# A change to a kernel

A Trainium2 kernel in raw Bass. Each change is traced through the code before it is run; then its result is given, and at the end why.

## The inputs

From the reference program:

~~~python
D_MODEL = 2048
BATCH = 1
SEQ = 256
DEPTH = 1
DEC_BATCH = 8
DEC_SEQ = 8
PAST_LEN = 2048
PAGE_SIZE = 128
A_WIDTH = D_MODEL // 4
A_GROUPS = 4
A_DIM = A_WIDTH // A_GROUPS
CHUNK = 128
B_WIDTH = D_MODEL // 2
B_HEAD_DIM = 64
B_HEADS = B_WIDTH // B_HEAD_DIM
M_WIDTH = D_MODEL // 4
M_HEADS = 4
M_HEAD_DIM = M_WIDTH // M_HEADS
N_MEM = 256
DILATIONS = ((128, 1), (512, 4), (2048, 16))
WINDOW_MAX = 2048
N_BUCKETS = 32
MAX_DISTANCE = 2048
N_GROUPS = 4
EXPERTS_PER_GROUP = 8
N_EXPERTS = N_GROUPS * EXPERTS_PER_GROUP
TOP_K = 2
EXPERT_FF = D_MODEL // 8
IN_COLS = 2 * A_WIDTH + 3 * B_WIDTH + M_WIDTH
EPS = 1e-6
kernel_name = "hybrid_gmlp_dilated_memory_hmoe_step"
_drawn_inputs = setup_inputs
def setup_inputs(seed: int = 0) -> dict:
    key = jax.random.key(seed)
    ks = jax.random.split(key, 32)
    f32 = jnp.float32
    def nrm(k, shape, scale=1.0):
        return jax.random.normal(k, shape, f32) * scale
    def gain(k, shape):
        return 1.0 + 0.01 * jax.random.normal(k, shape, f32)
    wb = min(WINDOW_MAX, PAST_LEN)
    dsc = D_MODEL ** -0.5
    return {
        "x_prompt": nrm(ks[0], (BATCH, SEQ, D_MODEL)),
        "x_sample": nrm(ks[1], (DEC_BATCH, DEC_SEQ, D_MODEL)),
        "mem_prompt": nrm(ks[2], (BATCH, N_MEM, D_MODEL)),
        "cache_win_k": nrm(ks[3], (DEPTH, DEC_BATCH, wb, B_HEADS, B_HEAD_DIM)),
        "cache_win_v": nrm(ks[4], (DEPTH, DEC_BATCH, wb, B_HEADS, B_HEAD_DIM)),
        "cache_mem_k": nrm(ks[5], (DEPTH, DEC_BATCH, N_MEM, M_HEADS, M_HEAD_DIM)),
        "cache_mem_v": nrm(ks[6], (DEPTH, DEC_BATCH, N_MEM, M_HEADS, M_HEAD_DIM)),
        "rel_bias": nrm(ks[7], (N_BUCKETS, B_HEADS), 0.2),
        "g_mix": gain(ks[8], (DEPTH, D_MODEL)),
        "w_in": nrm(ks[9], (DEPTH, D_MODEL, IN_COLS), dsc),
        "g_av": gain(ks[10], (DEPTH, A_GROUPS, A_DIM)),
        "w_s": nrm(ks[11], (DEPTH, A_GROUPS, CHUNK, CHUNK), CHUNK ** -0.5),
        "b_s": nrm(ks[12], (DEPTH, A_GROUPS, CHUNK), 0.1),
        "g_qb": gain(ks[13], (DEPTH, B_HEAD_DIM)),
        "g_kb": gain(ks[14], (DEPTH, B_HEAD_DIM)),
        "g_qm": gain(ks[15], (DEPTH, M_HEAD_DIM)),
        "g_km": gain(ks[16], (DEPTH, M_HEAD_DIM)),
        "g_mem": gain(ks[17], (DEPTH, D_MODEL)),
        "w_mem_kv": nrm(ks[18], (DEPTH, D_MODEL, 2 * M_WIDTH), dsc),
        "w_out": nrm(ks[19], (DEPTH, D_MODEL, D_MODEL), dsc),
        "g_ffn": gain(ks[20], (DEPTH, D_MODEL)),
        "w_router_group": nrm(ks[21], (DEPTH, D_MODEL, N_GROUPS), dsc),
        "w_router_expert": nrm(ks[22], (DEPTH, N_GROUPS, D_MODEL, EXPERTS_PER_GROUP), dsc),
        "w_gate": nrm(ks[23], (DEPTH, N_EXPERTS, D_MODEL, EXPERT_FF), dsc),
        "w_up": nrm(ks[24], (DEPTH, N_EXPERTS, D_MODEL, EXPERT_FF), dsc),
        "w_down": nrm(ks[25], (DEPTH, N_EXPERTS, EXPERT_FF, D_MODEL), EXPERT_FF ** -0.5),
    }
def setup_inputs(seed=0):
    import zlib
    import numpy as np
    out = dict(_drawn_inputs(seed))
    spreads = {}
    factors = {'g_mix': 3.21,
     'g_av': 4.063,
     'g_qb': 8.0,
     'g_kb': 5.852,
     'g_qm': 8.0,
     'g_km': 5.476,
     'g_mem': 5.628}
    for name, (base, spread) in spreads.items():
        noise = np.random.default_rng([zlib.crc32(name.encode()), seed]).standard_normal(out[name].shape)
        drawn = base * np.exp(spread * noise) if base else spread * noise
        out[name] = __import__('jax').numpy.asarray(drawn.astype(out[name].dtype))
    for name, factor in factors.items():
        out[name] = (out[name] * factor).astype(out[name].dtype)
    return out
~~~

## The kernel

This version passes the check below. Parts that the changes do not touch are left out, as marked.

~~~python
import math
from contextlib import ExitStack
import numpy as np
import concourse.bass as bass
from concourse import mybir
F32 = mybir.dt.float32
U32 = mybir.dt.uint32
I32 = mybir.dt.int32
ALU = mybir.AluOpType
ACT = mybir.ActivationFunctionType
X = mybir.AxisListType.X
ds = bass.ds
P = 128
D = 2048
KT = D // P
NPROMPT, NBATCH, NQ = 256, 8, 8
NSAMPLE = NBATCH * NQ
NT = NPROMPT + NSAMPLE
ROWS = [(0, 128), (128, 128), (256, 64)]
H, DH = 16, 64
HP = H // 2
G, DG = 4, 128
NMEM = 256
# ... lines 24 to 26 left out
COLS = 512
QTR = 4
K4 = KT // QTR
NCHUNK = 9
C_Q, C_K, C_QM, C_V, C_U, C_VA = 0, 2, 4, 5, 7, 8
KEYS_A, KEYS_B = 512, 768
KEYS = KEYS_A + KEYS_B
VT = KEYS // P
NKEY = KEYS + NSAMPLE
DIST0 = PAST + NQ - 1
# ... lines 37 to 44 stand in the diff
CST = {}
_at = 0
for _n, _w in (("ident", 128), ("flip", 128), ("ones", 128), ("ltri", 128), ("iota", 64), ("thr", 8), ("pairs", 12),
               ("gmix", 16), ("gmem", 16), ("bs", 4), ("bss", 4), ("wr", KT * 36), ("wst", 4 * 128), ("wsbd", 4 * 64),
# ... lines 49 to 53 left out
class Steps:
    def __init__(self, eng, sem):
        self.eng, self.sem, self.base, self.n = eng, sem, 0, 0
    def __call__(self, ins):
        self.n += 1
        ins.then_inc(self.sem, 1)
        self.eng.wait_ge(self.sem, self.base + self.n)
def hybrid_step(nc, x_rows, mem_rows, x_t, mem_t, w_proj, w_o, kc, vc, mkc, mvc, cst_d, gv_d, gffn_d,
                relb_d, onehot_d, w_gu, w_dn, empty_d, o_y, o_k, o_v, o_va, o_mk, o_mv,
                bias_d, n2_d, tab_d, y_d):
    with ExitStack() as ctx:
        def sb(name, shape, dt=F32):
            return ctx.enter_context(nc.sbuf_tensor(name, shape, dt))
        def sem(name):
            return ctx.enter_context(nc.semaphore(name))
# ... lines 69 to 73 left out
        ARENA = 49152
        arena = sb("arena", [P, ARENA])
        ps = ctx.enter_context(nc.psum_tensor("ps", [P, 8, 512], F32))
        def c(name, rows=P):
            a, w = CST[name]
            return cst[0:rows, a:a + w]
        def area(at, *dims):
            n = int(np.prod(dims))
            ap = arena[:, at:at + n]
            if len(dims) == 1:
                return ap
            names = "abcdef"[:len(dims)]
            return ap.rearrange(f"p ({' '.join(names)}) -> p {' '.join(names)}",
                                **{k: v for k, v in zip(names, dims)})
# ... lines 88 to 91 left out
        A_W, A_XT = 0, 8192
        A_Z = A_XT + KT * NT
        A_BP = A_Z + NCHUNK * 3 * COLS
        A_KV = A_BP + H * 256
        A_QT = A_KV + 2048
        A_KT = A_QT + HP * NT
        A_QMT = A_KT + HP * NT
        A_MKT = A_QMT + G * NT
        A_Y = A_MKT + G * NMEM
        A_BS = A_Y + KT * NT
        A_END = A_BS + 2176
        assert A_END <= ARENA, A_END
        wring = area(A_W, QTR, K4, COLS)
# ... lines 105 to 114 left out
        yT = area(A_Y, KT, NT)
        bias_s = area(A_BS, 2168)
        xst = area(A_QT, 2, D)
# ... lines 118 to 132 left out
        assert 2 * HP * KEYS <= A_Z + C_V * 3 * COLS
        mkb = area(0, 2, 16, NMEM)
        mvb = area(10240, 2, 4, 2, COLS)
        A_RB = A_Z + C_U * 3 * COLS
        sc_s = area(A_RB, NKEY)
        pt_s = area(A_RB + 1344, 11, P)
# ... lines 139 to 164 stand in the diff
        mi = area(R0 + 144, 3, 8).bitcast(U32)
        grp = area(R0 + 168, 3, 1)
        goh = area(R0 + 171, 3, 4)
        prod = area(R0 + 183, 3, 4, 8)
        esel = area(R0 + 279, 3, 8)
        top = area(R0 + 303, 3, 8)
        ti = area(R0 + 327, 3, 8).bitcast(U32)
        tif = area(R0 + 351, 3, 2)
# ... lines 173 to 179 stand in the diff
        base = area(R0 + 907, 32)
        ge4 = area(R0 + 939, 2, 3, 4)
        rankf = area(R0 + 963, 2, 3)
        basef = area(R0 + 969, 2, 3)
        fullf = area(R0 + 975, 2, 3)
        pick = area(R0 + 1035, 3, 32)
        slotf = area(R0 + 1131, 2, 3)
# ... lines 187 to 197 stand in the diff
        dst_cur = [idx[:, 22 + s:23 + s] for s in range(2)]
        s_cst, s_gv, s_relb = sem("s_cst"), sem("s_gv"), sem("s_relb")
        s_xst = [sem(f"s_xst{i}") for i in range(2)]
        s_xt, s_memt = sem("s_xt"), sem("s_memt")
        w_loaded = [sem(f"w_loaded{i}") for i in range(QTR)]
        w_used, gemm_done, z_ready = sem("w_used"), sem("gemm_done"), sem("z_ready")
        dv, ac, po = sem("dv"), sem("ac"), sem("po")
        pe_seen, pool_seen = sem("pe_seen"), sem("pool_seen")
        flip_mm, flip_used = sem("flip_mm"), sem("flip_used")
        dset, xt_scaled, sumsq, ms_ready, rs_ready = sem("dset"), sem("xt_scaled"), sem("sumsq"), sem("ms_ready"), sem("rs_ready")
        tab_mm, tab_cp, tab_out, bp_loaded, bs_loaded = sem("tab_mm"), sem("tab_cp"), sem("tab_out"), sem("bp_loaded"), sem("bs_loaded")
        normed, gelu_done, tr_done, tr_used = sem("normed"), sem("gelu_done"), sem("tr_done"), sem("tr_used")
        st_mem, st_k, st_v, st_va, st_y = (sem(n) for n in ("st_mem", "st_k", "st_v", "st_va", "st_y"))
        sc_read, sy_free, y_free, srec, route_d, route_e = (sem(n) for n in (
            "sc_read", "sy_free", "y_free", "srec", "route_d", "route_e"))
        sc_mm, mx_ready, exp_done, p_ready, pt_mm, pt_ready, pv_mm, y_used = (sem(n) for n in (
            "sc_mm", "mx_ready", "exp_done", "p_ready", "pt_mm", "pt_ready", "pv_mm", "y_used"))
        gate_mm, gated, gate_tr, gate_y = sem("gate_mm"), sem("gated"), sem("gate_tr"), sem("gate_y")
        pad_ready, mem_loaded, msc_mm, mmx, mexp, mpt_mm, mpt_ready, mpv_mm, m_masked, mfold_mm, my_ready = (sem(n) for n in (
            "pad_ready", "mem_loaded", "msc_mm", "mmx", "mexp", "mpt_mm", "mpt_ready", "mpv_mm", "m_masked", "mfold_mm", "my_ready"))
        k_loaded = [sem(f"k_loaded{i}") for i in range(3)]
        v_loaded, qpad_ready, s_mm, s_used, smx, sexp, spt_mm, spt_ready, spv_mm, s_masked, fold_mm, y_copied = (sem(n) for n in (
            "v_loaded", "qpad_ready", "s_mm", "s_used", "smx", "sexp", "spt_mm", "spt_ready", "spv_mm", "s_masked", "fold_mm", "y_copied"))
        wo_loaded = [sem(f"wo_loaded{i}") for i in range(QTR)]
        wo_used, wo_done, x_again, h_ready = sem("wo_used"), sem("wo_done"), sem("x_again"), sem("h_ready")
# ... lines 223 to 230 stand in the diff
        y_stored = [sem(f"y_stored{s}") for s in range(2)]
        back = [sem(f"back{t}") for t in range(3)]
        final, moe_dv, idx_cp = sem("final"), sem("moe_dv"), sem("idx_cp")
        NORM_X, NORM_MEM = 0, 3
        st_rs = stat[:, 8:16]
# ... lines 236 to 244 left out
        def _(sp):
            sp.dma_start(cst[:, :], cst_d).then_inc(s_cst, 16)
            sp.dma_start(memT, mem_t).then_inc(s_memt, 16)
            for q in range(QTR):
                sp.dma_start(wring[:, q], w_proj[0, q]).then_inc(w_loaded[q], 16)
            for n in range(2):
                sp.dma_start(xst[:, n], mem_rows[n * P:(n + 1) * P, :]).then_inc(s_xst[n], 16)
            sp.dma_start(xT, x_t).then_inc(s_xt, 16)
            sp.dma_start(gv[:, :], gv_d.partition_broadcast(P)).then_inc(s_gv, 16)
# ... lines 254 to 259 stand in the diff
            def next_chunk(ch, before):
                for q in range(QTR):
                    if q < QTR - 1:
                        sp.wait_ge(w_used, (ch - 1) * (QTR - 1) + q + 1)
                    else:
                        sp.wait_ge(gemm_done, before)
                    sp.dma_start(wring[:, q], w_proj[ds(ch, 1), q]).then_inc(w_loaded[q], 16)
            next_chunk(1, 2)
            with sp.Fori(2, NCHUNK + 2) as ch:
# ... lines 269 to 284 left out
            with sp.Fori(1, NBATCH) as b:
                for n, (kp, a, e) in enumerate(((kA, 0, 4096), (kB1, 4096, 8192), (kB2, 8192, 10240))):
                    sp.wait_ge(s_mm, (b - 1) * 3 + n + 1)
                    sp.dma_start(kp, kc[ds(b, 1), :, a:e]).then_inc(k_loaded[n], 16)
                sp.wait_ge(spv_mm, b)
                sp.dma_start(vbuf, vc[ds(b, 1)]).then_inc(v_loaded, 16)
            sp.wait_ge(s_mm, 3 * NBATCH)
            for q in range(QTR):
                sp.dma_start(wring[:, q], w_o[0, q]).then_inc(wo_loaded[q], 16)
            sp.wait_ge(fold_mm, NBATCH)
# ... lines 295 to 325 stand in the diff
            pe.wait_ge(s_relb, 32)
            for n in range(TABLE // 512):
# ... lines 328 to 341 stand in the diff
                        last.then_inc(w_used, 1)
            pe.wait_ge(xt_scaled, 1)
            for ch in range(2):
                chunk(3 * ch, memT, ROWS[:2], 16 * (ch + 1))
            pe.wait_ge(bp_loaded, 16)
            pe.wait_ge(tab_cp, TABLE // 512)
            for n in range(H // 2):
                if n >= 2:
                    pe.wait_ge(flip_used, n - 1)
                mm(ps[:, 6 + n % 2, :], c("flip"), bias_r[:, 2 * n:2 * n + 2, :], start=True, stop=True).then_inc(flip_mm, 1)
            pe.wait_ge(xt_scaled, 2)
            pe.wait_ge(z_ready, 4)
            with pe.Fori(0, NCHUNK // 2) as i:
                for s in range(2):
                    pe.wait_ge(z_ready, i * 6 + (4 + 3 * (s - 1)))
                    chunk(3 * s, xT, ROWS, i * 32 + 16 * (s + 3))
            pe.wait_ge(z_ready, 4 + 3 * (NCHUNK - 2))
# ... lines 359 to 529 left out
            with pe.Fori(1, NBATCH) as b:
# ... lines 531 to 535 left out
            fold(NBATCH + 1)
            pe.wait_ge(y_copied, NBATCH)
            def out_chunk(bank, load_value):
# ... lines 539 to 548 stand in the diff
                        last.then_inc(wo_used, 1)
            out_chunk(0, 16)
            out_chunk(3, 32)
            pe.wait_ge(h_ready, 3)
            out_chunk(0, 48)
            pe.wait_ge(h_ready, 6)
            out_chunk(3, 64)
            pe.wait_ge(h_ready, 12)
            for t, (r0, m) in enumerate(ROWS):
                pe.wait_ge(n2_ready, t + 1)
                for k4 in range(4):
# ... lines 560 to 562 left out
                    for k in range(4):
                        kt = k4 * 4 + k
# ... lines 565 to 576 left out
            for t in range(3):
                last = mm(ps[:, 3, 96:128], c("ones"), asum[:, t, :], start=t == 0, stop=t == 2)
            last.then_inc(ranks, 1)
            def turn_x(s, value):
                pe.wait_ge(gathered[s], value)
                pe.sem_inc(pe_seen, 1)
                for kt in range(KT):
                    last = tr(ps[:, 1 + kt // 8, (kt % 8) * 64:(kt % 8) * 64 + 64], xg[0:BLOCK, s, kt * 128:(kt + 1) * 128],
# ... lines 585 to 622 stand in the diff
                for t in range(2):
                    act.wait_ge(gemm_done, ch * 2 + t + 1)
                    nc.scalar.activation((mk, mv)[ch][:, t], ps[:, 3 * ch + t, :], ACT.Copy,
                                         scale=st_rs[:, NORM_MEM + t:NORM_MEM + t + 1]).then_inc(z_ready, 1)
# ... lines 627 to 634 stand in the diff
            out(NCHUNK - 1, 0, 4 + 3 * (NCHUNK - 1))
            act.wait_ge(z_ready, 4 + 3 * NCHUNK)
            act.wait_ge(po, 2)
            nc.scalar.activation(z[:, C_U:C_VA + 1], z[:, C_U:C_VA + 1], ACT.Gelu).then_inc(gelu_done, 1)
            act.wait_ge(tab_cp, TABLE // 512)
            dst = [(mkT[:, g, :], NMEM) for g in range(G)] + [(qT[:, n, :], NT) for n in range(HP)] \
                + [(kT[:, n, :], NT) for n in range(HP)] + [(qmT[:, g, :], NT) for g in range(G)]
            for n, (d, w) in enumerate(dst):
                act.wait_ge(tr_done, n + 1)
                copy(d, ps[:, 6 + n % 2, 0:w]).then_inc(tr_used, 1)
# ... lines 645 to 648 left out
            def memory_copy(r):
                act.wait_ge(mpt_mm, r + 1)
                copy(pt_m[:, r], ps[:, 7, 256 * r:256 * r + 256].rearrange("p (t n) -> p t n", t=2)).then_inc(mpt_ready, 1)
# ... lines 652 to 675 left out
            with act.Fori(0, NBATCH) as b:
                act.wait_ge(smx, b + 1)
                nc.scalar.activation(sc_s, sc_s, ACT.Exp, bias=st_m[:, 10:11], accum_out=st_l[:, 10:11]).then_inc(sexp, 1)
                for n in range(3):
                    act.wait_ge(spt_mm, b * 3 + n + 1)
                    if n < 2:
                        copy(pt_s[:, 4 * n:4 * n + 4], ps[:, 3 + n, :].rearrange("p (t n) -> p t n", t=4)).then_inc(spt_ready, 1)
                    else:
                        copy(pt_s[:, 8:10], ps[:, 5, 0:256].rearrange("p (t n) -> p t n", t=2))
                        copy(pt_s[0:64, 10], ps[0:64, 5, 256:384]).then_inc(spt_ready, 1)
            act.wait_ge(spv_mm, NBATCH)
            for t, (_, m) in enumerate(ROWS):
                act.wait_ge(h_ready, 10 + t)
                nc.scalar.activation(n2[0:m, t], hres[0:m, t], ACT.Square, accum_out=st_h[0:m, t:t + 1]).then_inc(sumsq, 1)
            for j in range(12):
                t, k4 = j // 4, j % 4
                r0, m = ROWS[t]
                act.wait_ge(n2_tr, j + 1)
                copy(n2T[:, 4 * k4:4 * k4 + 4, r0:r0 + m],
                     ps[:, j % 2, :].rearrange("p (k n) -> p k n", k=4)[:, :, 0:m]).then_inc(n2T_ready, 1)
# ... lines 696 to 714 stand in the diff
            V = nc.vector
            V.memset(stat[:, :], 1.0).then_inc(dset, 1)
            dve.wait_ge(s_cst, 16)
            dve.wait_ge(s_memt, 16)
            V.tensor_tensor(memT, memT, c("gmem").unsqueeze(2).to_broadcast([P, KT, NMEM]), ALU.mult).then_inc(xt_scaled, 1)
# ... lines 720 to 723 left out
            V.tensor_tensor(xT, xT, c("gmix").unsqueeze(2).to_broadcast([P, KT, NT]), ALU.mult).then_inc(xt_scaled, 1)
            dve.wait_ge(sumsq, 5)
            V.tensor_scalar(stat[:, 0:5], stat[:, 0:5], 1.0 / D, EPS, ALU.mult, ALU.add).then_inc(ms_ready, 1)
# ... lines 727 to 730 left out
            def norm(src, groups, e, gain, scratch, need):
                dve.wait_ge(z_ready, need)
# ... lines 733 to 738 left out
                for k in range(n):
                    v = src[:, k].rearrange("p (h e) -> p h e", e=e)
                    hh = COLS // e
# ... lines 742 to 744 left out
                for k in range(n):
                    v = src[:, k].rearrange("p (h e) -> p h e", e=e)
                    hh = COLS // e
# ... lines 748 to 844 left out
            def soften(b):
# ... lines 846 to 856 left out
                V.tensor_reduce(st_m[:, 10:11], sc_s, X, ALU.max, negate=True).then_inc(smx, 1)
                dve.wait_ge(sexp, b + 1)
                V.reciprocal(st_r[:, 10:11], st_l[:, 10:11]).then_inc(srec, 1)
            dve.sem_inc(s_masked, 1)
# ... lines 861 to 870 left out
                y_out(b - 1)
            dve.wait_ge(srec, NBATCH)
            dve.wait_ge(spv_mm, NBATCH)
# ... lines 874 to 891 stand in the diff
            dve.wait_ge(logits, 1)
            lg = ps[:, 2, 0:108].rearrange("p (t n) -> p t n", t=3)
            for t, m in ((slice(0, 2), P), (slice(2, 3), 64)):
# ... lines 895 to 901 left out
            iota = c("iota")
# ... lines 903 to 910 left out
            for k in range(2):
                link(V.tensor_tensor(moh[:, k], iota[:, 0:32].unsqueeze(1).to_broadcast([P, 3, 32]),
                                     eid[:, :, k:k + 1].to_broadcast([P, 3, 32]), ALU.is_equal))
            link(V.memset(moh[64:128, :, 2, :], 0.0))
            V.tensor_tensor(asum, moh[:, 0], moh[:, 1], ALU.add).then_inc(onehots, 1)
            V.tensor_tensor(dd, top[:, :, 1:2], top[:, :, 0:1], ALU.subtract).then_inc(route_d, 1)
            dve.wait_ge(route_e, 1)
            link(V.tensor_scalar(w1p, dd, 1.0, None, ALU.add))
            link(V.reciprocal(wk[:, 0], w1p))
# ... lines 920 to 928 stand in the diff
            for k in range(2):
                link(V.tensor_tensor(pick, moh[:, k], ps[:, 3, 0:96].rearrange("p (t e) -> p t e", t=3), ALU.mult))
                link(V.tensor_reduce(rankf[:, k], pick, X, ALU.add))
# ... lines 932 to 966 stand in the diff
                    last = V.scalar_tensor_tensor(hres[0:m, t], yg[0:m, k, t], wk[0:m, k, t], hres[0:m, t], ALU.mult, ALU.add)
                    if k == 0:
                        last.then_inc(moe_dv, 1)
# ... lines 970 to 972 left out
        def _(pool):
# ... lines 974 to 1016 left out
            pool.wait_ge(n2_stored, 48)
# ... lines 1018 to 1021 left out
            for half in range(2):
                pool.dma_start(idx_all[64 * half:64 * half + 64], tab_d.rearrange("(p n) f -> p n f", p=BLOCK)).then_inc(idx_in, 16)
            pool.wait_ge(idx_in, 32)
            for s in range(2):
                g.tensor_copy(row_cur[s], idx_all[0:BLOCK, s, 0:1]).then_inc(idx_cp, 1)
            g.tensor_scalar(idx_all[64:128, :, 1], idx_all[64:128, :, 1], 1.0, None, ALU.add).then_inc(idx_cp, 1)
# ... lines 1028 to 1054 stand in the diff
                    pool.dma_start(yg[0:m, k, t, :].rearrange("p (a n) -> p a n", a=2),
                                   y_d[2 * (k * NT + r0):2 * (k * NT + r0 + m), :].rearrange("(p a) n -> p a n", a=2)).then_inc(back[t], 16)
            for t, (r0, m) in enumerate(ROWS):
                pool.wait_ge(final, t + 1)
                pool.dma_start(o_y[r0:r0 + m, :], hres[0:m, t]).then_inc(st_y, 16)
# ... lines 1060 to 1066 left out
def constants():
# ... lines 1068 to 1077 left out
    c["iota"][:] = np.arange(64)
    h, q = np.divmod(np.arange(P), NQ)
    c["wmask"][:] = (h % 4)[:, None] == np.arange(256) // DH
    c["wsel"][:] = h[:, None] // 4 * NQ + q[:, None] == np.arange(32)
# ... lines 1082 to 1088 stand in the diff
def kernel(**inputs):
    import concourse.bacc as _bacc
    from concourse.bass_utils import run_bass_kernel_spmd as _run
    a = {k: np.asarray(v) for k, v in inputs.items()}
    onehot, c = constants()
    x = np.concatenate([a["x_prompt"].reshape(NPROMPT, D), a["x_sample"].reshape(NSAMPLE, D)])
    mem = a["mem_prompt"].reshape(NMEM, D)
# ... lines 1096 to 1102 left out
    w_o = np.stack([chunks(w_out[:, n * 512:(n + 1) * 512]) for n in range(4)])
# ... lines 1104 to 1106 left out
        return np.concatenate([late, early], axis=1)
# ... lines 1108 to 1129 left out
    w_gu = np.stack([a["w_gate"][0], a["w_up"][0]], axis=1).reshape(NEXP, 2, KT, P, FF).transpose(0, 3, 1, 2, 4)
    w_dn = a["w_down"][0].reshape(NEXP, 2, P, D).transpose(0, 2, 1, 3)
# ... lines 1132 to 1156 left out
~~~

## The check

Each version is built for the chip and then run in the instruction-level simulator with its race detector on. The run must end, and the outputs must be finite and agree with the reference within bounds. A version can fail by a data race, a semaphore race, a deadlock, NaN or inf, wrong values, a read of memory that it has not written, or a refusal by the build. The simulator fills memory that was never written with NaN and refuses most reads of bytes that still belong to an earlier tile. The race detector takes semaphore waits and drains, with what follows from them, as order. Queue order serves between TensorE's matmuls and transposes, except in the row-tile case below; on another engine it does not order a compute instruction's write after an earlier compute instruction's read, whatever the distance. It also counts as data races, when nothing orders them, two engines on one PSUM bank and 32-partition quadrant, reads included; two matmuls from different row tiles of one tiling mode into one bank and quadrant; and two Pool instructions in which different Q7 cores both read or both write the same 16 partitions, the cores being counted from each operand's start partition. A wait on an engine's compute instruction covers its earlier compute instructions. Most reads of SBUF or PSUM bytes last written under another tensor's name are refused, padding included.

## Change 1, to the kernel above

~~~diff
--- before.py
+++ after.py
@@ -37,8 +37,10 @@
 TABLE = 2560
 NEXP, NGRP, EPG, FF = 32, 4, 8, 256
 BLOCK = 64
-NBLK = (2 * NT - NEXP) // BLOCK + NEXP + 1
-NBLK += NBLK % 2
+UNROLL = 2
+NMORE = (2 * NT - 2) // BLOCK + 1
+NMORE += -NMORE % UNROLL
+NBLK = NEXP + NMORE
 NTAB = NBLK + 2
 S_WIN = DH ** -0.5
 S_MEM = DG ** -0.5
@@ -139,26 +141,29 @@
         qpad = area(A_RB + 1344 + 1408, HP * 144)
         y_s = area(A_RB + 3904, 256)
         assert 3904 + 256 <= 2 * 3 * COLS + 4096
-        A_H = A_RB + 512
+        EW = 2 * KT * FF + 2 * D
+        A_EW = [8192 + EW * s for s in range(UNROLL)]
+        wgu = [area(at, 2, KT, FF) for at in A_EW]
+        wdn = [area(at + 2 * KT * FF, 2, D) for at in A_EW]
+        A_H = 8192 + UNROLL * EW
         hres = area(A_H, 3, D)
-        n2 = area(10240, 3, D)
-        n2T = area(16384, KT, NT)
-        gff = area(21504, D)
-        wgu = area(0, 2, 2, KT, FF)
-        wdn = area(16384, 2, 2, D)
-        assert 24576 <= A_H and A_H + 3 * D <= A_KV
-        A_E = A_H + 3 * D
-        xg = area(A_E, 2, D)
-        xgT = area(A_E + 2 * D, KT, BLOCK)
-        E0 = A_E + 2 * D + KT * BLOCK
-        gu_sb = area(E0, FF)
-        sg = area(E0 + 256, 2, BLOCK)
-        actT = area(E0 + 384, 2, BLOCK)
-        y_sb = area(E0 + 512, 2, 1024)
-        eblk_i = area(E0 + 2560, NBLK).bitcast(I32)
-        cnt_i = area(E0 + 2624, 8).bitcast(I32)
-        idx_all = area(E0 + 2640, 2 * NTAB).bitcast(U32).rearrange("p (n f) -> p n f", f=2)
-        R0 = E0 + 2730
+        assert A_H + 3 * D <= A_Y
+        n2 = area(0, 3, D)
+        n2T = area(A_Y, KT, NT)
+        gff = area(A_BS, D)
+        xg = area(A_Y, 2, D)
+        xgT = area(A_Y + 2 * D, KT, BLOCK)
+        assert A_Y + 2 * D + KT * BLOCK <= A_BS
+        gu_sb = area(0, FF)
+        sg = area(256, 2, BLOCK)
+        actT = area(384, 2, BLOCK)
+        y_sb = area(512, 2, 1024)
+        A_I = A_BS + D
+        eblk_i = area(A_I, NBLK).bitcast(I32)
+        cnt_i = area(A_I + 64, 8).bitcast(I32)
+        idx_all = area(A_I + 72, 2 * NTAB).bitcast(U32).rearrange("p (n f) -> p n f", f=2)
+        assert A_I + 72 + 2 * NTAB <= ARENA
+        R0 = 3 * D
         g8 = area(R0, 3, 8)
         el = area(R0 + 24, 3, 32)
         mx = area(R0 + 120, 3, 8)
@@ -173,7 +178,7 @@
         eid = area(R0 + 357, 3, 2)
         moh = area(R0 + 363, 2, 3, 32)
         asum = area(R0 + 555, 3, 32)
-        cmp5 = area(R0 + 651, 32, 5)
+        cmp4 = area(R0 + 651, 32, 4)
         nb = area(R0 + 811, 32)
         zer = area(R0 + 843, 32)
         incl = area(R0 + 875, 32)
@@ -187,11 +192,11 @@
         dd = area(R0 + 1137, 3, 1)
         w1p = area(R0 + 1140, 3, 1)
         wk = area(R0 + 1143, 2, 3, 1)
-        cmpb = area(R0 + 1149, NBLK, 32)
-        ebf = area(R0 + 1149 + NBLK * 32, NBLK)
-        cntf = area(R0 + 1149 + NBLK * 33, 8)
-        assert R0 + 1149 + NBLK * 33 + 8 <= ARENA
-        yg = area(0, 2, 3, D)
+        cmpb = area(R0 + 1149, NMORE, 32)
+        ebf = area(R0 + 1149 + NMORE * 32, NMORE)
+        cntf = area(R0 + 1149 + NMORE * 33, 8)
+        assert R0 + 1149 + NMORE * 33 + 8 <= 8192
+        yg = area(8192, 2, 3, D)
         slot_u = idx[:, 0:6].rearrange("p (k t) -> p k t", k=2)
         pair_u = idx[:, 8:20].rearrange("p (k t f) -> p k t f", k=2, t=3)
         row_cur = [idx[0:BLOCK, 20 + s:21 + s] for s in range(2)]
@@ -223,8 +228,8 @@
         n2_ready, n2_tr, n2T_ready, logits, routed, n2_stored, tab_zero, slots_out, idx_in = (sem(n) for n in (
             "n2_ready", "n2_tr", "n2T_ready", "logits", "routed", "n2_stored", "tab_zero", "slots_out", "idx_in"))
         onehots, ranks = sem("onehots"), sem("ranks")
-        gu_loaded = [sem(f"gu_loaded{i}") for i in range(2)]
-        dn_loaded = [sem(f"dn_loaded{i}") for i in range(2)]
+        gu_loaded = [sem(f"gu_loaded{i}") for i in range(UNROLL)]
+        dn_loaded = [sem(f"dn_loaded{i}") for i in range(UNROLL)]
         gathered = [sem(f"gathered{s}") for s in range(2)]
         xg_tr, xgT_ready, gu_mm, gu_copied, at_mm, silu_done, act_ready, dn_mm, y_ready = (sem(n) for n in (
             "xg_tr", "xgT_ready", "gu_mm", "gu_copied", "at_mm", "silu_done", "act_ready", "dn_mm", "y_ready"))
@@ -254,6 +259,8 @@
             for n, (r0, m) in enumerate(ROWS):
                 sp.wait_ge(sumsq, n + 1)
                 sp.dma_start(xst[0:m, n % 2], x_rows[r0:r0 + m, :]).then_inc(s_xst[n % 2], 16)
+                if m < P:
+                    sp.dma_start(xst[m:2 * m, n % 2], x_rows[r0:r0 + m, :]).then_inc(s_xst[n % 2], 16)
             sp.wait_ge(tab_out, 16)
             sp.dma_start(bias_r, bass.AP(tensor=bias_d.tensor, offset=DIST0 - 255, ap=[[1, P], [TABLE, H], [1, 256]])
                          ).then_inc(bp_loaded, 16)
@@ -295,31 +302,30 @@
             sp.wait_ge(st_v, 48)
             for n, (r0, m) in enumerate(ROWS):
                 sp.dma_start(hres[0:m, n], x_rows[r0:r0 + m, :]).then_inc(x_again, 16)
-            with sp.Fori(1, 4) as ch:
+            sp.dma_start(gff, gffn_d.partition_broadcast(P)).then_inc(x_again, 16)
+            for ch in range(1, 4):
                 for q in range(QTR):
                     if q < QTR - 1:
                         sp.wait_ge(wo_used, (ch - 1) * (QTR - 1) + q + 1)
                     else:
                         sp.wait_ge(wo_done, ch * 3)
-                    sp.dma_start(wring[:, q], w_o[ds(ch, 1), q]).then_inc(wo_loaded[q], 16)
-            sp.dma_start(gff, gffn_d.partition_broadcast(P)).then_inc(x_again, 16)
+                    sp.dma_start(wring[:, q], w_o[ch, q]).then_inc(wo_loaded[q], 16)
+                    if q == 0 and ch <= UNROLL:
+                        sp.dma_start(wgu[ch - 1], w_gu[ch - 1]).then_inc(gu_loaded[ch - 1], 16)
+                    if q == 2 and ch <= UNROLL:
+                        sp.dma_start(wdn[ch - 1], w_dn[ch - 1]).then_inc(dn_loaded[ch - 1], 16)
             for n, (r0, m) in enumerate(ROWS):
                 sp.wait_ge(n2_ready, n + 1)
                 sp.dma_start(n2_d[r0:r0 + m, :], n2[0:m, n]).then_inc(n2_stored, 16)
             sp.wait_ge(routed, 1)
-            sp.wait_ge(n2_stored, 48)
-            pairs = sp.value_load(cnt_i[0:1, 0:1], min_val=1, max_val=NBLK // 2)
-            for s in range(2):
-                e = sp.value_load(eblk_i[0:1, s:s + 1], min_val=0, max_val=NEXP - 1)
-                sp.dma_start(wgu[:, s], w_gu[ds(e, 1)]).then_inc(gu_loaded[s], 16)
-                sp.dma_start(wdn[:, s], w_dn[ds(e, 1)]).then_inc(dn_loaded[s], 16)
-            with sp.Fori(1, pairs) as i:
-                for s in range(2):
-                    e = sp.value_load(eblk_i[0:1, ds(i * 2 + s, 1)], min_val=0, max_val=NEXP - 1)
-                    sp.wait_ge(gu_mm, i * 2 + (s - 1))
-                    sp.dma_start(wgu[:, s], w_gu[ds(e, 1)]).then_inc(gu_loaded[s], 16)
-                    sp.wait_ge(dn_mm, i * 2 + (s - 1))
-                    sp.dma_start(wdn[:, s], w_dn[ds(e, 1)]).then_inc(dn_loaded[s], 16)
+            steps = sp.value_load(cnt_i[0:1, 0:1], min_val=NEXP // UNROLL, max_val=NBLK // UNROLL)
+            with sp.Fori(1, steps) as i:
+                for s in range(UNROLL):
+                    e = sp.value_load(eblk_i[0:1, ds(i * UNROLL + s, 1)], min_val=0, max_val=NEXP - 1)
+                    sp.wait_ge(gu_mm, i * UNROLL + (s + 1 - UNROLL))
+                    sp.dma_start(wgu[s], w_gu[ds(e, 1)]).then_inc(gu_loaded[s], 16)
+                    sp.wait_ge(dn_mm, i * UNROLL + (s + 1 - UNROLL))
+                    sp.dma_start(wdn[s], w_dn[ds(e, 1)]).then_inc(dn_loaded[s], 16)
         @block.tensor
         def _(pe):
             mm, tr = nc.tensor.matmul, nc.tensor.transpose
@@ -328,14 +334,21 @@
                 if n >= 2:
                     pe.wait_ge(tab_cp, n - 1)
                 mm(ps[0:H, 6 + n % 2, :], relb[:, :], onehot[:, n * 512:(n + 1) * 512], start=True, stop=True).then_inc(tab_mm, 1)
+            def tile_product(bank, t, m, src, q):
+                for k in range(K4):
+                    kt = q * K4 + k
+                    if m == P:
+                        last = mm(ps[:, bank + t, :], src(kt), wring[:, q, k, :], start=kt == 0, stop=kt == KT - 1)
+                    else:
+                        for j in range(2):
+                            last = mm(ps[64 * j:64 * j + 64, bank + t, 0:256], src(kt), wring[:, q, k, 256 * j:256 * j + 256],
+                                      start=kt == 0, stop=kt == KT - 1)
+                return last
             def chunk(bank, src, rows, load_value):
                 for q in range(QTR):
                     pe.wait_ge(w_loaded[q], load_value)
                     for t, (r0, m) in enumerate(rows):
-                        for k in range(K4):
-                            kt = q * K4 + k
-                            last = mm(ps[0:m, bank + t, :], src[:, kt, r0:r0 + m], wring[:, q, k, :],
-                                      start=kt == 0, stop=kt == KT - 1)
+                        last = tile_product(bank, t, m, lambda kt: src[:, kt, r0:r0 + m], q)
                         if q == QTR - 1:
                             last.then_inc(gemm_done, 1)
                     if q < QTR - 1:
@@ -539,10 +552,7 @@
                 for q in range(QTR):
                     pe.wait_ge(wo_loaded[q], load_value)
                     for t, (r0, m) in enumerate(ROWS):
-                        for k in range(K4):
-                            kt = q * K4 + k
-                            last = mm(ps[0:m, bank + t, :], yT[:, kt, r0:r0 + m], wring[:, q, k, :],
-                                      start=kt == 0, stop=kt == KT - 1)
+                        last = tile_product(bank, t, m, lambda kt: yT[:, kt, r0:r0 + m], q)
                         if q == QTR - 1:
                             last.then_inc(wo_done, 1)
                     if q < QTR - 1:
@@ -585,38 +595,39 @@
                               ident[0:BLOCK, 0:BLOCK])
                 last.then_inc(xg_tr, 1)
             pe.wait_ge(routed, 1)
-            pairs = pe.value_load(cnt_i[0:1, 0:1], min_val=1, max_val=NBLK // 2)
+            steps = pe.value_load(cnt_i[0:1, 0:1], min_val=NEXP // UNROLL, max_val=NBLK // UNROLL)
             turn_x(0, 16)
-            with pe.Fori(0, pairs) as i:
-                for s in range(2):
-                    pe.wait_ge(xgT_ready, i * 4 + 2 * (s + 1))
+            with pe.Fori(0, steps) as i:
+                for s in range(UNROLL):
+                    r = s % 2
+                    pe.wait_ge(xgT_ready, i * (2 * UNROLL) + 2 * (s + 1))
                     pe.wait_ge(gu_loaded[s], i * 16 + 16)
                     for kt in range(KT):
                         for u in range(2):
-                            last = mm(ps[64 * u:64 * u + 64, 0, 0:FF], xgT[:, kt, :], wgu[:, s, u, kt, :],
+                            last = mm(ps[64 * u:64 * u + 64, 0, 0:FF], xgT[:, kt, :], wgu[s][:, u, kt, :],
                                       start=kt == 0, stop=kt == KT - 1)
                     last.then_inc(gu_mm, 1)
-                    turn_x(1 - s, i * 16 + 16 * (s + 1))
-                    pe.wait_ge(gu_copied, i * 2 + s + 1)
+                    turn_x(1 - r, i * (8 * UNROLL) + 16 * ((s + 1) // 2 + 1))
+                    pe.wait_ge(gu_copied, i * UNROLL + s + 1)
                     for j in range(2):
                         last = tr(ps[:, 3, j * 128:(j + 1) * 128], gu_sb[:, j * 128:(j + 1) * 128], ident)
                     last.then_inc(at_mm, 1)
-                    pe.wait_ge(act_ready, i * 2 + s + 1)
+                    pe.wait_ge(act_ready, i * UNROLL + s + 1)
                     pe.wait_ge(dn_loaded[s], i * 16 + 16)
                     for j in range(2):
                         for b in range(2):
                             for half in range(2):
                                 n = 2 * half + b
-                                last = mm(ps[64 * half:64 * half + 64, 4 + 2 * s + b, :], actT[:, j, :],
-                                          wdn[:, s, j, n * 512:(n + 1) * 512], start=j == 0, stop=j == 1)
+                                last = mm(ps[64 * half:64 * half + 64, 4 + 2 * r + b, :], actT[:, j, :],
+                                          wdn[s][:, j, n * 512:(n + 1) * 512], start=j == 0, stop=j == 1)
                     last.then_inc(dn_mm, 1)
         @block.scalar
         def _(act):
             copy = nc.scalar.copy
-            tiles = [(P, NORM_MEM), (P, NORM_MEM + 1)] + [(m, NORM_X + t) for t, (_, m) in enumerate(ROWS)]
+            tiles = [(P, NORM_MEM), (P, NORM_MEM + 1)] + [(P, NORM_X + t) for t in range(len(ROWS))]
             act.wait_ge(dset, 1)
             for n, (m, col) in enumerate(tiles):
-                act.wait_ge(s_xst[n % 2], 16 * (n // 2 + 1))
+                act.wait_ge(s_xst[n % 2], 16 * (n // 2 + 1 + (n == 4)))
                 nc.scalar.activation(xst[0:m, n % 2], xst[0:m, n % 2], ACT.Square, accum_out=stat[0:m, col:col + 1]).then_inc(sumsq, 1)
             act.wait_ge(rs_ready, 1)
             for ch in range(2):
@@ -627,8 +638,11 @@
             def out(ch, s, done):
                 for t, (_, m) in enumerate(ROWS):
                     act.wait_ge(gemm_done, done + t + 1)
-                    nc.scalar.activation(z[0:m, ds(ch, 1), t, :], ps[0:m, 3 * s + t, :], ACT.Copy,
-                                         scale=st_rs[0:m, NORM_X + t:NORM_X + t + 1]).then_inc(z_ready, 1)
+                    for j in range(P // m):
+                        w = COLS * m // P
+                        last = nc.scalar.activation(z[0:m, ds(ch, 1), t, w * j:w * j + w], ps[m * j:m * j + m, 3 * s + t, 0:w], ACT.Copy,
+                                                    scale=st_rs[m * j:m * j + m, NORM_X + t:NORM_X + t + 1])
+                    last.then_inc(z_ready, 1)
             with act.Fori(0, NCHUNK // 2) as i:
                 for s in range(2):
                     out(i * 2 + s, s, i * 6 + (4 + 3 * s))
@@ -696,19 +710,19 @@
             act.wait_ge(route_d, 1)
             nc.scalar.activation(dd, dd, ACT.Exp).then_inc(route_e, 1)
             act.wait_ge(routed, 1)
-            pairs = act.value_load(cnt_i[0:1, 0:1], min_val=1, max_val=NBLK // 2)
+            steps = act.value_load(cnt_i[0:1, 0:1], min_val=NEXP // UNROLL, max_val=NBLK // UNROLL)
             act.wait_ge(xg_tr, 1)
             copy(xgT[:, 8:16], ps[:, 2, :].rearrange("p (k n) -> p k n", k=8)).then_inc(xgT_ready, 1)
-            with act.Fori(0, pairs) as i:
-                for s in range(2):
-                    act.wait_ge(xg_tr, i * 2 + s + 2)
+            with act.Fori(0, steps) as i:
+                for s in range(UNROLL):
+                    act.wait_ge(xg_tr, i * UNROLL + s + 2)
                     copy(xgT[:, 8:16], ps[:, 2, :].rearrange("p (k n) -> p k n", k=8)).then_inc(xgT_ready, 1)
-                    act.wait_ge(at_mm, i * 2 + s + 1)
+                    act.wait_ge(at_mm, i * UNROLL + s + 1)
                     nc.scalar.activation(sg, ps[:, 3, 0:256].rearrange("p (j n) -> p j n", j=2)[:, :, 0:BLOCK],
                                          ACT.Silu).then_inc(silu_done, 1)
-                    act.wait_ge(dn_mm, i * 2 + s + 1)
-                    act.wait_ge(y_free, i * 2 + s + 1)
-                    copy(y_sb[:, s, 512:1024], ps[:, 5 + 2 * s, :]).then_inc(y_ready, 1)
+                    act.wait_ge(dn_mm, i * UNROLL + s + 1)
+                    act.wait_ge(y_free, i * UNROLL + s + 1)
+                    copy(y_sb[:, s % 2, 512:1024], ps[:, 5 + 2 * (s % 2), :]).then_inc(y_ready, 1)
         @block.vector
         def _(dve):
             link = Steps(dve, dv)
@@ -874,18 +888,20 @@
             mask(NBATCH - 1)
             dve.wait_ge(fold_mm, NBATCH)
             y_out(NBATCH - 1)
-            dve.wait_ge(x_again, 48)
+            dve.wait_ge(x_again, 64)
             V.memset(st_h, 1.0)
             for ch in range(4):
                 for t, (_, m) in enumerate(ROWS):
                     dve.wait_ge(wo_done, 3 * ch + t + 1)
-                    hh = hres[0:m, t, ch * 512:(ch + 1) * 512]
-                    V.tensor_tensor(hh, ps[0:m, 3 * (ch % 2) + t, :], hh, ALU.add).then_inc(h_ready, 1)
+                    for j in range(P // m):
+                        w = COLS * m // P
+                        hh = hres[0:m, t, ch * 512 + w * j:ch * 512 + w * j + w]
+                        last = V.tensor_tensor(hh, ps[m * j:m * j + m, 3 * (ch % 2) + t, 0:w], hh, ALU.add)
+                    last.then_inc(h_ready, 1)
             dve.wait_ge(sumsq, 8)
             V.tensor_scalar(st_h, st_h, 1.0 / D, EPS, ALU.mult, ALU.add).then_inc(ms_ready, 1)
             state["n"] += 1
             dve.wait_ge(rs_ready, state["n"])
-            dve.wait_ge(x_again, 64)
             for t, (_, m) in enumerate(ROWS):
                 V.scalar_tensor_tensor(n2[0:m, t], hres[0:m, t], st_hr[0:m, t:t + 1], gff[0:m, :], ALU.mult, ALU.mult).then_inc(n2_ready, 1)
             link(V.memset(area(R0, 120), -3e38))
@@ -920,9 +936,9 @@
             link(V.tensor_tensor(wk[:, 1], dd, wk[:, 0], ALU.mult))
             dve.wait_ge(ranks, 1)
             link(V.tensor_copy(nb, ps[:, 3, 96:128]))
-            link(V.tensor_tensor(cmp5, nb.unsqueeze(2).to_broadcast([P, 32, 5]),
-                                 c("thr")[:, 0:5].unsqueeze(1).to_broadcast([P, 32, 5]), ALU.is_gt))
-            link(V.tensor_reduce(nb, cmp5, X, ALU.add))
+            link(V.tensor_tensor(cmp4, nb.unsqueeze(2).to_broadcast([P, 32, 4]),
+                                 c("thr")[:, 0:4].unsqueeze(1).to_broadcast([P, 32, 4]), ALU.is_gt))
+            link(V.tensor_reduce(nb, cmp4, X, ALU.add))
             link(V.memset(zer, 0.0))
             link(V.tensor_tensor_scan(incl, nb, zer, 0.0, ALU.add, ALU.add))
             link(V.tensor_tensor(base, incl, nb, ALU.subtract))
@@ -932,35 +948,41 @@
                 link(V.tensor_tensor(pick, moh[:, k], base.unsqueeze(1).to_broadcast([P, 3, 32]), ALU.mult))
                 link(V.tensor_reduce(basef[:, k], pick, X, ALU.add))
             link(V.tensor_tensor(ge4, rankf.unsqueeze(3).to_broadcast([P, 2, 3, 4]),
-                                 c("thr")[:, 1:5].unsqueeze(1).unsqueeze(1).to_broadcast([P, 2, 3, 4]), ALU.is_ge))
+                                 c("thr")[:, 0:4].unsqueeze(1).unsqueeze(1).to_broadcast([P, 2, 3, 4]), ALU.is_ge))
             link(V.tensor_reduce(fullf, ge4, X, ALU.add))
-            link(V.scalar_tensor_tensor(slotf, rankf, float(NTAB), basef, ALU.mult, ALU.add))
-            link(V.scalar_tensor_tensor(slotf, fullf, float(1 - BLOCK * NTAB), slotf, ALU.mult, ALU.add))
+            own = eid.rearrange("p t k -> p k t")
+            link(V.scalar_tensor_tensor(slotf, basef, float(NEXP - 1), fullf, ALU.add, ALU.add))
+            link(V.tensor_tensor(slotf, slotf, own, ALU.subtract))
+            link(V.tensor_tensor(slotf, slotf, ge4[:, :, :, 0], ALU.mult))
+            link(V.tensor_tensor(slotf, slotf, own, ALU.add))
+            link(V.scalar_tensor_tensor(slotf, rankf, float(NTAB), slotf, ALU.mult, ALU.add))
+            link(V.scalar_tensor_tensor(slotf, fullf, float(-BLOCK * NTAB), slotf, ALU.mult, ALU.add))
             link(V.tensor_copy(slot_u, slotf))
             link(V.tensor_copy(pair_u, c("pairs").rearrange("p (k t f) -> p k t f", k=2, t=3)))
-            link(V.tensor_tensor(cmpb, incl.unsqueeze(1).to_broadcast([P, NBLK, 32]),
-                                 iota[:, 0:NBLK].unsqueeze(2).to_broadcast([P, NBLK, 32]), ALU.is_le))
+            link(V.tensor_tensor(cmpb, incl.unsqueeze(1).to_broadcast([P, NMORE, 32]),
+                                 iota[:, 0:NMORE].unsqueeze(2).to_broadcast([P, NMORE, 32]), ALU.is_le))
             link(V.tensor_reduce(ebf, cmpb, X, ALU.add))
             link(V.tensor_scalar(ebf, ebf, float(NEXP - 1), None, ALU.min))
-            link(V.tensor_copy(eblk_i, ebf))
-            link(V.tensor_scalar(cntf[:, 0:1], incl[:, 31:32], 0.5, 0.25, ALU.mult, ALU.add))
+            link(V.tensor_copy(eblk_i[:, NEXP:NBLK], ebf))
+            link(V.tensor_copy(eblk_i[:, 0:NEXP], iota[:, 0:NEXP]))
+            link(V.tensor_scalar(cntf[:, 0:1], incl[:, 31:32], 1.0 / UNROLL, NEXP // UNROLL + 0.5 - 0.5 / UNROLL, ALU.mult, ALU.add))
             V.tensor_copy(cnt_i[:, 0:1], cntf[:, 0:1]).then_inc(routed, 1)
             dve.wait_ge(routed, 1)
-            pairs = dve.value_load(cnt_i[0:1, 0:1], min_val=1, max_val=NBLK // 2)
+            steps = dve.value_load(cnt_i[0:1, 0:1], min_val=NEXP // UNROLL, max_val=NBLK // UNROLL)
             dve.wait_ge(xg_tr, 1)
             V.tensor_copy(xgT[:, 0:8], ps[:, 1, :].rearrange("p (k n) -> p k n", k=8)).then_inc(xgT_ready, 1)
-            with dve.Fori(0, pairs) as i:
-                for s in range(2):
-                    dve.wait_ge(gu_mm, i * 2 + s + 1)
+            with dve.Fori(0, steps) as i:
+                for s in range(UNROLL):
+                    dve.wait_ge(gu_mm, i * UNROLL + s + 1)
                     V.tensor_copy(gu_sb, ps[:, 0, 0:FF]).then_inc(gu_copied, 1)
-                    dve.wait_ge(xg_tr, i * 2 + s + 2)
+                    dve.wait_ge(xg_tr, i * UNROLL + s + 2)
                     V.tensor_copy(xgT[:, 0:8], ps[:, 1, :].rearrange("p (k n) -> p k n", k=8)).then_inc(xgT_ready, 1)
-                    dve.wait_ge(silu_done, i * 2 + s + 1)
+                    dve.wait_ge(silu_done, i * UNROLL + s + 1)
                     V.tensor_tensor(actT, sg, ps[:, 3, 0:256].rearrange("p (j n) -> p j n", j=2)[:, :, BLOCK:2 * BLOCK],
                                     ALU.mult).then_inc(act_ready, 1)
-                    dve.wait_ge(dn_mm, i * 2 + s + 1)
-                    dve.wait_ge(y_free, i * 2 + s + 1)
-                    V.tensor_copy(y_sb[:, s, 0:512], ps[:, 4 + 2 * s, :]).then_inc(y_ready, 1)
+                    dve.wait_ge(dn_mm, i * UNROLL + s + 1)
+                    dve.wait_ge(y_free, i * UNROLL + s + 1)
+                    V.tensor_copy(y_sb[:, s % 2, 0:512], ps[:, 4 + 2 * (s % 2), :]).then_inc(y_ready, 1)
             for t, (_, m) in enumerate(ROWS):
                 dve.wait_ge(back[t], 32)
                 for k in range(2):
@@ -1028,27 +1050,27 @@
             pool.wait_ge(idx_cp, 3)
             for s in range(2):
                 pool.indirect_dma_start(xg[0:BLOCK, s, :], None, n2_d, bass.IndirectOffsetOnAxis(ap=row_cur[s], axis=0)).then_inc(gathered[s], 16)
-            pairs = pool.value_load(cnt_i[0:1, 0:1], min_val=1, max_val=NBLK // 2)
-            g.sem_inc(y_free, 1)
-            with pool.Fori(0, pairs) as i:
-                for s in range(2):
-                    pool.wait_ge(xg_tr, i * 2 + s + 1)
-                    pool.wait_ge(gathered[s], i * 16 + 16)
-                    g.tensor_copy(row_cur[s], idx_all[0:BLOCK, ds(i * 2 + s + 2, 1), 0]).then_inc(idx_cp, 1)
-                    g.tensor_copy(dst_cur[s], idx_all[:, ds(i * 2 + s, 1), 1]).then_inc(idx_cp, 1)
-                    pool.wait_ge(idx_cp, i * 4 + (2 * s + 5))
+            steps = pool.value_load(cnt_i[0:1, 0:1], min_val=NEXP // UNROLL, max_val=NBLK // UNROLL)
+            g.sem_inc(y_free, 2)
+            with pool.Fori(0, steps) as i:
+                for s in range(UNROLL):
+                    r = s % 2
+                    pool.wait_ge(xg_tr, i * UNROLL + s + 1)
+                    pool.wait_ge(gathered[r], i * (8 * UNROLL) + 16 * (s // 2 + 1))
+                    g.tensor_copy(row_cur[r], idx_all[0:BLOCK, ds(i * UNROLL + s + 2, 1), 0]).then_inc(idx_cp, 1)
+                    g.tensor_copy(dst_cur[r], idx_all[:, ds(i * UNROLL + s, 1), 1]).then_inc(idx_cp, 1)
+                    pool.wait_ge(idx_cp, i * (2 * UNROLL) + (2 * s + 5))
                     g.sem_inc(pool_seen, 1)
-                    pool.indirect_dma_start(xg[0:BLOCK, s, :], None, n2_d, bass.IndirectOffsetOnAxis(ap=row_cur[s], axis=0)).then_inc(gathered[s], 16)
-                    pool.wait_ge(y_ready, i * 4 + 2 * (s + 1))
+                    pool.indirect_dma_start(xg[0:BLOCK, r, :], None, n2_d, bass.IndirectOffsetOnAxis(ap=row_cur[r], axis=0)).then_inc(gathered[r], 16)
+                    pool.wait_ge(y_ready, i * (2 * UNROLL) + 2 * (s + 1))
                     g.sem_inc(pool_seen, 1)
-                    pool.indirect_dma_start(y_d, bass.IndirectOffsetOnAxis(ap=dst_cur[s], axis=0), y_sb[:, s, :], None,
-                                            bounds_check=4 * NT - 1, oob_is_err=False).then_inc(y_stored[s], 16)
-                    pool.wait_ge(y_stored[1 - s], i * 16 + 16 * s)
+                    pool.indirect_dma_start(y_d, bass.IndirectOffsetOnAxis(ap=dst_cur[r], axis=0), y_sb[:, r, :], None,
+                                            bounds_check=4 * NT - 1, oob_is_err=False).then_inc(y_stored[r], 16)
+                    pool.wait_ge(y_stored[r], i * (8 * UNROLL) + 16 * (s // 2 + 1))
                     g.sem_inc(y_free, 1)
-            for s in range(2):
-                pool.wait_ge(y_stored[s], pairs * 16)
-                pool.wait_ge(gathered[s], pairs * 16 + 16)
-            pool.wait_ge(dn_mm, pairs * 2)
+            for r in range(2):
+                pool.wait_ge(gathered[r], steps * (8 * UNROLL) + 16)
+            pool.wait_ge(dn_mm, steps * UNROLL)
             g.sem_inc(pool_seen, 1)
             for t, (r0, m) in enumerate(ROWS):
                 for k in range(2):
@@ -1082,7 +1104,7 @@
     b, h = h // G, h % G
     c["mmask"][:] = h[:, None] == np.arange(512) // DG
     c["msel"][:] = b[:, None] * NQ + q[:, None] == np.arange(32)
-    c["thr"][:, 0:5] = np.arange(5) * BLOCK
+    c["thr"][:, 0:4] = np.arange(1, 5) * BLOCK
     tok = np.arange(P)[:, None] + np.array([r0 for r0, _ in ROWS])
     c["pairs"][:] = np.stack([np.stack([tok, 2 * (k * NT + tok)], axis=-1) for k in range(2)], axis=1).reshape(P, 12)
     return onehot, c
~~~

### Trace

1. The diff in order.
 - Constants: `UNROLL=2`, `NMORE`, `NBLK=NEXP+NMORE`.
 - Arena map of the MoE phase: weights, `hres`, `n2`, `n2T`, `gff`, `xg`, `xgT`, small tiles, `R0`, `yg`.
 - `cmp4`, `cmpb`, `ebf`, `cntf` sizes; semaphore lists by `UNROLL`.
 - SP: second copy of the sample rows into `xst[m:2m]`; `gff` load moved up; `w_o` loop unrolled with first expert loads inside; `n2_stored` wait dropped.
 - PE: `tile_product` splits the 64-row tile over two column halves, in `chunk` and `out_chunk`; MoE loop indices.
 - ACT and DVE: evacuation in two halves; slot arithmetic; MoE loops.
 - Pool: `y_free` starts at 2, `y_stored[r]` waited each step; `thr` starts at 64.

2. Constants. `NMORE=638//64+1=10`, even, so `NBLK=42` and `NTAB=44`. The old formula gives 608//64+33=42 as well, so the table in DRAM keeps its size. Extra blocks need ranks of 64 or more; 640 pairs give at most nine, within ten.

3. Map in words. `A_Z=13312`, `A_BP=27136`, `A_KV=31232`, `A_QT=33280`, `A_Y=40704`, `A_BS=45824`, `A_END=48000`. `EW=12288`: `wgu[0]` 8192–16384, `wdn[0]` to 20480, `wgu[1]` to 28672, `wdn[1]` to 32768, `hres` to 38912, under `A_Y`. `xg`+`xgT` end at 40704+5120=45824, equal to `A_BS`. `A_I=47872`, end 48032 against 49152. `R0` data end at 6144+1149+330+8=7631, under 8192. All assertions hold.

4. Does `n2` at 0–6144 overwrite `wring` while PE still reads it? `wring` quarters 0–2 are 0–6144, quarter 3 is 6144–8192. ACT's Square into `n2` waits `h_ready >= 10`, after `wo_done` 10, the quarter-3 product of tile 0 in the last chunk. Quarters 0–2 of that chunk were issued before it; the Trainium skill's TensorE page says matmuls complete in program order. Tiles 1 and 2 then read only quarter 3. The first `R0` write comes after DVE waited `wo_done` 12. Closed exactly at the boundary.

5. Early weights. SP passes `fold_mm >= 8` and `st_v >= 48` before them. `wgu[0]` and `wdn[0]` cover 8192–20480, the old key and value buffers, whose readers precede the last fold. `wgu[1]` goes out at `ch=2`, q=0, after `wo_used >= 4`, hence after PE's `y_copied` wait; it covers V, `sc_s`, `pt_s`, `qpad`, `y_s`, all finished. None of these loads waits on something later, so no cycle arises. Shapes: `w_gu[0]` is [P,2,KT,FF], matching `wgu[0]`.

6. `hres` and `wdn[1]` now cover `A_KV`, `qT`, `kT` and part of `qmT`. PE and DVE readers precede `fold_mm` 8. The o_mk/o_mv stores under `st_mem` stand in omitted lines, as does their wait. The old `xg` at 30720–34816 also covered `A_KV`, so some wait exists, though its place is not printed. This stays a residual doubt.

7. `gff` at `A_BS` replaces `bias_s`, last read in `soften`, before the last fold. `x_again` gets four loads and DVE waits the full 64, so no partial sum of increments can satisfy it.

8. `n2T` over `yT`: PE starts the transposes after `h_ready` 12, so `yT` reads are over. `xg` over `n2T`: the gather needs slot tables that come after `logits`. `gu_sb`, `sg`, `actT`, `y_sb` over `n2`: pool waits `n2_stored` 48 before gathering, PE waits `gathered`, and DVE and ACT follow PE. SP's dropped wait is therefore unneeded; its loop loads touch only weights.

9. Sample tile. `xst[0]` semaphore: 16, 32, then two loads reach 64; ACT's n=4 waits 16*(2+1+1)=64. Rows 64–127 now get their own `stat` column entry, so `st_rs[64:128]` holds the sample scale. The extra load follows `sumsq` 3.

10. PSUM. `ps[0:64, bank+2, 0:256]` and `ps[64:128, bank+2, 0:256]` interleave two groups in one bank. Would one `start` clear the other? The Trainium skill's PSUM page clears per bank and 32-partition quadrant; the halves use quadrants 0–1 and 2–3, so they are independent. Both use all 128 rows, so only column tiles differ. ACT and DVE read only columns 0–255, all written. DVE's add has one PSUM and one SBUF input, so the two-SBUF-quadrant hang on the VectorE page does not apply. ACT's scale starts with its input. `z_ready` and `h_ready` ride the second half and cover the first; totals stay 3 per chunk.

11. Slots. `fullf` counts thresholds 64..256 at or below rank. Rank 10: ge4[0]=0, block = expert, row 10. Rank 70: block = base+31+1 = 32+base, slot 44*70-64*44 gives row 6. Rank 319: full=4, block 35+base, row 63. `nb` for count 64 is 0, for 65 is 1. `cmpb` maps extra block i to its expert. `own` reads `eid` over all partitions, already read in full by `moh`.

12. Trip count: X extras give X/2+16.25; X=0 gives 16, X=9 gives 20.75. The old odd total 33 gave 16.75 where 17 was needed, so conversion rounds; 20.75 becomes 21, enough for 41. The largest lookahead index is 40+1+2=43, inside 44. `eblk_i[0:32]` is `iota`, matching preloaded experts 0 and 1.

13. Loop counts. `turn_x`: s=0 slot 1 at 16i+16, s=1 slot 0 at 16i+32, as gathered. SP at i=1 s=0 waits `gu_mm` 1; at i=20 s=1, 40. `idx_cp` at trip 0 is 5 then 7, matching 3+2 per step. `y_free`: steps 0 and 1 pass on 2; step 2 needs 3, which pool adds after the store of step 0 in slot 0. `dst_cur[r]` is rewritten only after its store was waited.

14. Cycle? Pool's gather for step n+2 is issued before its `y_ready` wait, and PE needs only gathers issued earlier. ACT and DVE get `y_free` n+1 from step n-2's completed store. No cycle. At the end every store was waited in-loop, the extra gathers are waited, and `dn_mm` precedes `yg` over expert slot 0's weights.

15. Forecast: the aliasing, counts and slot arithmetic close. The riskiest new access is `n2` over `wring`, closed by `act.wait_ge(h_ready, 10 + t)` and PE order; the remaining risk is the unprinted `st_mem` wait. The version should pass.

Verdict before the run: it passes the check (chance of passing: 77 in 100).

### Result

The version passed the check.

## Why change 1 passed

A near version failed with a semaphore race:

~~~text
SemaphoreRace: DVE (I-2785) waits for semaphore $190 x_again >= 48, which can be met by SP (I-197) (incremented it to 16), SP (I-198) (incremented it to 32), SP (I-199) (incremented it to 48) and also by SP (I-198) (incremented it to 32), SP (I-199) (incremented it to 48), SP (I-200) (incremented it to 64): on hardware the wait may pass after either.
~~~

From that version to this one:

~~~diff
--- before.py
+++ after.py
@@ -889,5 +889,5 @@
             dve.wait_ge(fold_mm, NBATCH)
             y_out(NBATCH - 1)
-            dve.wait_ge(x_again, 48)
+            dve.wait_ge(x_again, 64)
             V.memset(st_h, 1.0)
             for ch in range(4):
@@ -903,5 +903,4 @@
             state["n"] += 1
             dve.wait_ge(rs_ready, state["n"])
-            dve.wait_ge(x_again, 64)
             for t, (_, m) in enumerate(ROWS):
                 V.scalar_tensor_tensor(n2[0:m, t], hres[0:m, t], st_hr[0:m, t:t + 1], gff[0:m, :], ALU.mult, ALU.mult).then_inc(n2_ready, 1)
@@ -1053,6 +1052,5 @@
                 pool.indirect_dma_start(xg[0:BLOCK, s, :], None, n2_d, bass.IndirectOffsetOnAxis(ap=row_cur[s], axis=0)).then_inc(gathered[s], 16)
             steps = pool.value_load(cnt_i[0:1, 0:1], min_val=NEXP // UNROLL, max_val=NBLK // UNROLL)
-            g.sem_inc(y_stored[1], 16)
-            g.sem_inc(y_free, 1)
+            g.sem_inc(y_free, 2)
             with pool.Fori(0, steps) as i:
                 for s in range(UNROLL):
@@ -1069,8 +1067,7 @@
                     pool.indirect_dma_start(y_d, bass.IndirectOffsetOnAxis(ap=dst_cur[r], axis=0), y_sb[:, r, :], None,
                                             bounds_check=4 * NT - 1, oob_is_err=False).then_inc(y_stored[r], 16)
-                    pool.wait_ge(y_stored[1 - r], i * (8 * UNROLL) + 16 * (s // 2 + 1))
+                    pool.wait_ge(y_stored[r], i * (8 * UNROLL) + 16 * (s // 2 + 1))
                     g.sem_inc(y_free, 1)
             for r in range(2):
-                pool.wait_ge(y_stored[r], steps * (8 * UNROLL) + 16 * r)
                 pool.wait_ge(gathered[r], steps * (8 * UNROLL) + 16)
             pool.wait_ge(dn_mm, steps * UNROLL)
~~~

The place where it could most easily have broken is `x_again`. The change moves the `gff` load directly behind the three `hres` loads, so all four DMAs add 16 each to one semaphore with no wait between them.

The near version still had `dve.wait_ge(x_again, 48)`. Its message says that 48 can be met by SP I-197, I-198 and I-199, or by I-198, I-199 and I-200. SP issues three `hres` loads and then `gff`, so I-200, which brings the count to 64, is the `gff` load, so the first `hres` tile could be unlanded when the wait passes. The checker's rule, stated in the message, is that a wait which different increments can meet is a semaphore race. The Trainium skill's DMA page supports it: two DMAs in flight on one semaphore can fill each other's count.

This version has `dve.wait_ge(x_again, 64)` at the first use. Four loads give 64 in total, so only all of them together meet it. That wait also covers `gff`, so the later wait could go. The other lines that differ, on `y_stored` and `y_free`, are not named by the message.

The kernel before the change could wait for 48 because its `gff` load followed `sp.wait_ge(wo_done, ch * 3)` up to 9. The third output chunk that wait needs comes after `pe.wait_ge(h_ready, 3)`, hence after DVE had passed 48.

The trace in hindsight. The deciding step is 7: four loads, a wait for the full 64, and no partial sum that can satisfy it. Step 15 put the greatest risk on `n2` over `wring`; the near version broke at `x_again` instead.

Step 6 left the `st_mem` wait open, and step 7 placed the last read of `bias_s` in `soften`, whose body is largely left out. Both rested on unprinted lines. Step 12 inferred rounding from the old block count. The pass settles the first two for the checker, and for the run inputs the trip count too. Other block totals are not run, nor is a chip.

To carry over. When a DMA load is moved up beside others that increment the same semaphore, check that each wait on it leaves out no increment that is ordered neither after that wait nor after the increments it counts, and look for the wait that separated them before the move.
